# A change to a kernel

A Trainium2 kernel in Tile. Each change is traced through the code before it is run; then its result is given, and at the end why.

## The inputs

From the reference program:

~~~python
D_MODEL = 1024
BATCH = 1
SEQ = 1024
DEPTH = 1
DEC_BATCH = 8
DEC_SEQ = 4
PAST_LEN = 1024
PAGE_SIZE = 128
D_CONV = D_MODEL
CONV_WIDTH = 3
HEAD_DIM = 64
HEADS_PER_GROUP = 8
DILATED_GROUPS = ((128, 1), (512, 4), (2048, 16))
N_GROUPS = 3
D_ATT = HEADS_PER_GROUP * HEAD_DIM
D_QKV = N_GROUPS * D_ATT
D_FF = 4 * D_MODEL
N_BUCKETS = 32
MAX_DISTANCE = 2048
BLOCK = 128
N_MOD = 6
RMS_EPS = 1e-6
ATT_SCALE = HEAD_DIM ** -0.5
PROJ_SIZES = (D_CONV, D_CONV, D_CONV, D_QKV, D_QKV, D_QKV, D_MODEL, D_MODEL)
D_PROJ = 3 * D_CONV + 3 * D_QKV + 2 * D_MODEL
kernel_name = "gated_conv_dilated_swa_hybrid_step"
_drawn_inputs = setup_inputs
def setup_inputs(seed: int = 0) -> dict:
    key = jax.random.key(seed)
    ks = jax.random.split(key, 32)
    f32 = jnp.float32
    def nrm(k, shape, scale=1.0):
        return jax.random.normal(k, shape, f32) * scale
    wb = [min(w, PAST_LEN) for (w, _) in DILATED_GROUPS]
    kv = lambda kk, n: nrm(kk, (DEPTH, DEC_BATCH, n, HEADS_PER_GROUP, HEAD_DIM))
    return {
        "x_prompt": nrm(ks[0], (BATCH, SEQ, D_MODEL)),
        "x_sample": nrm(ks[1], (DEC_BATCH, DEC_SEQ, D_MODEL)),
        "c_prompt": nrm(ks[2], (BATCH, D_MODEL)),
        "c_sample": nrm(ks[3], (DEC_BATCH, D_MODEL)),
        "state_conv": nrm(ks[4], (DEPTH, DEC_BATCH, CONV_WIDTH - 1, D_CONV)),
        "cache_k1": kv(ks[5], wb[0]),
        "cache_v1": kv(ks[6], wb[0]),
        "cache_k2": kv(ks[7], wb[1]),
        "cache_v2": kv(ks[8], wb[1]),
        "cache_k3": kv(ks[9], wb[2]),
        "cache_v3": kv(ks[10], wb[2]),
        "rel_bias": nrm(ks[11], (N_BUCKETS, N_GROUPS * HEADS_PER_GROUP), 0.5),
        "norm1_g": 1.0 + nrm(ks[12], (DEPTH, D_MODEL), 0.02),
        "norm2_g": 1.0 + nrm(ks[13], (DEPTH, D_MODEL), 0.02),
        "w_ada": nrm(ks[14], (DEPTH, D_MODEL, N_MOD * D_MODEL), 0.5 * D_MODEL ** -0.5),
        "b_ada": nrm(ks[15], (DEPTH, N_MOD * D_MODEL), 0.02),
        "w_in": nrm(ks[16], (DEPTH, D_MODEL, D_PROJ), D_MODEL ** -0.5),
        "conv_w": nrm(ks[17], (DEPTH, CONV_WIDTH, D_CONV), CONV_WIDTH ** -0.5),
        "q_norm_g": 1.0 + nrm(ks[18], (DEPTH, HEAD_DIM), 0.02),
        "k_norm_g": 1.0 + nrm(ks[19], (DEPTH, HEAD_DIM), 0.02),
        "w_conv_out": nrm(ks[20], (DEPTH, D_CONV, D_MODEL), D_CONV ** -0.5),
        "w_attn_out": nrm(ks[21], (DEPTH, D_ATT, D_MODEL), D_ATT ** -0.5),
        "w_o": nrm(ks[22], (DEPTH, D_MODEL, D_MODEL), D_MODEL ** -0.5),
        "w_mlp_in": nrm(ks[23], (DEPTH, D_MODEL, D_FF), D_MODEL ** -0.5),
        "w_mlp_out": nrm(ks[24], (DEPTH, D_FF, D_MODEL), D_FF ** -0.5),
    }
def setup_inputs(seed=0):
    import zlib
    import numpy as np
    out = dict(_drawn_inputs(seed))
    spreads = {}
    factors = {'rel_bias': 5.202, 'norm2_g': 6.183, 'q_norm_g': 26.903, 'k_norm_g': 7.802}
    for name, (base, spread) in spreads.items():
        noise = np.random.default_rng([zlib.crc32(name.encode()), seed]).standard_normal(out[name].shape)
        drawn = base * np.exp(spread * noise) if base else spread * noise
        out[name] = __import__('jax').numpy.asarray(drawn.astype(out[name].dtype))
    for name, factor in factors.items():
        out[name] = (out[name] * factor).astype(out[name].dtype)
    return out
~~~

## The kernel

This version passes the check below. Parts that the changes do not touch are left out, as marked.

~~~python
from collections import deque
from contextlib import ExitStack
import numpy as np
import concourse.bass as bass
import concourse.tile as tile
from concourse import mybir
F32 = mybir.dt.float32
F32R = mybir.dt.float32r
AF = mybir.ActivationFunctionType
ALU = mybir.AluOpType
AX = mybir.AxisListType
PSUM = bass.MemoryType.PSUM
DRAM = bass.MemoryType.DRAM
P = 128
T = 1056
NP = 1024
CH = 352
NCH = 3
KD = 8
NPC2 = NP - 2 * CH
H = 264
NPH = NP - 3 * H
N0, N1, N2 = P, 512, 256
ORDER = (1, 2, 0)
NB = 8
NT = 4
HD = 64
EPS = 1e-6
NEG = -1.0e30
LOW = -3.0e38
RW = 383
DIL = (1, 4, 16)
NBLK = 8
NG = 4
NPG, NHF = 34, 5
class Trunk:
    def __init__(self, ctx, tc, t):
        self.tc, self.nc, self.t = tc, tc.nc, t
        pool = lambda **kw: ctx.enter_context(tc.tile_pool(**kw))
        self.cp = pool(name="const", bufs=1)
        self.pg = pool(name="pages", bufs=NPG)
# ... lines 42 to 45 left out
        self.dp = pool(name="scratch", bufs=1, space=DRAM)
        self.bg = deque()
        self.paced = [deque(), deque()]
        self.pause = [0, 0]
# ... lines 50 to 59 left out
    def page(self, name, shape=(P, T), dt=F32):
        return self.pg.tile(list(shape), dt, name=name, tag="pg")
    def half(self, name, shape=(P, 512), dt=F32):
        return self.pg.tile(list(shape), dt, name=name, tag="hf", bufs=NHF)
    def chunk(self, name, shape=(P, CH), dt=F32):
        return self.ck.tile(list(shape), dt, name=name, tag="ck")
    def bank(self, tag):
        tag = {"ada": "s"}.get(tag, tag)
        bufs = {"g": 3, "s": 2}.get(tag, 1)
        return self.pp.tile([P, 512], F32, name="ps_" + tag, tag="ps_" + tag, bufs=bufs)
    def evac(self, out, in_):
        n = 1
        for d in in_.shape[1:]:
            n *= d
        a, d = 0.2 + n / 1120.0, 0.12 + n / 960.0
        if self.act_load + a <= self.dve_load + d:
            self.act_load += a
            self.nc.scalar.copy(out, in_)
        else:
            self.dve_load += d
            self.nc.vector.tensor_copy(out, in_)
    def turn(self, out, in_, ident):
        self.nc.tensor.transpose(out, in_, ident)
    def slot(self):
        due = [f for n, f in self.later if n <= 1]
        self.later = [(n - 1, f) for n, f in self.later if n > 1]
        for f in due:
            f()
        self.credit = min(self.credit + self.rate, 2 * self.rate) if self.bg else 0.0
        before = self.credit
        while self.bg and self.credit > 0:
            try:
                cost = next(self.bg[0])
                if cost is None:
                    break
                self.credit -= cost
            except StopIteration:
                self.bg.popleft()
        self.work = max(0.0, self.work - (before - self.credit))
        for i, lane in enumerate(self.paced):
            self.pause[i] = self.pause[i] - 1 if lane else 0
            while lane and self.pause[i] <= 0:
                try:
                    self.pause[i] += next(lane[0])
                except StopIteration:
                    lane.popleft()
    def flush_later(self):
        while self.later:
            due = [f for n, f in self.later if n <= 1]
            self.later = [(n - 1, f) for n, f in self.later if n > 1]
            for f in due:
                f()
    def need(self, key):
        while key not in self.ready:
            try:
                next(self.bg[0])
            except StopIteration:
                self.bg.popleft()
    def flush_paced(self):
        for lane in self.paced:
            while lane:
                for _ in lane.popleft():
                    pass
    def flush_bg(self):
        while self.bg:
            for _ in self.bg.popleft():
                pass
    def split(self, hi, lo, src, n, hi_on="act", lo_on="dve"):
        nc = self.nc
        if hi_on == "act":
            nc.scalar.copy(hi, src)
        else:
            nc.vector.tensor_copy(hi, src)
        eng = nc.vector if lo_on == "dve" else nc.gpsimd
        eng.tensor_tensor(out=lo, in0=src, in1=hi.bitcast(F32), op=ALU.subtract)
    def wtile(self, name, dt=F32):
        return self.wp.tile([P, 1024], dt, name=name, tag="w", bufs=8)
    def plan_weights(self, srcs):
        self.srcs = srcs
        self.raw, self.wt = {}, {}
        self.nload = self.nprep = 0
        self.prods = deque()
        self.stream = self.products()
        self.nprod = 0
    def load_to(self, i):
        while self.nload <= min(i, len(self.srcs) - 1):
            ws = []
            for src in self.srcs[self.nload]:
                w = self.wtile("wraw")
                self.nc.sync.dma_start(out=w, in_=src)
                ws.append(w)
            self.raw[self.nload] = ws
            self.nload += 1
    def prep_to(self, i, lazy=False):
        while self.nprep <= min(i, len(self.srcs) - 1):
            if len(self.srcs[self.nprep]) == 2:
                return
            self.load_to(self.nprep)
            (w,) = self.raw.pop(self.nprep)
            hi, lo = self.wtile("whi", F32R), self.wtile("wlo", F32R)
            for s in (slice(0, 512), slice(512, 1024)):
                self.nc.scalar.copy(hi[:, s], w[:, s])
            def low(hi=hi, lo=lo, w=w):
                for s in (slice(0, 512), slice(512, 1024)):
                    self.nc.vector.tensor_tensor(out=lo[:, s], in0=w[:, s], in1=hi[:, s].bitcast(F32), op=ALU.subtract)
            if lazy:
                self.later.append((1, low))
            else:
                low()
            del w
            self.wt[self.nprep] = (hi, lo)
            self.nprep += 1
            n = self.nprep
            if n < len(self.srcs) and len(self.srcs[n]) == 1:
                n += 1
            if n < len(self.srcs) and len(self.srcs[n]) == 1:
                self.load_to(n)
    def products(self):
        nc = self.nc
        for i, e in enumerate(self.srcs):
            if len(e) != 2:
                continue
            self.load_to(i)
            r1, r2 = self.raw.pop(i)
            self.nprep = i + 1
            a11, a12, a21, a22 = r1[:, 0:512], r1[:, 512:1024], r2[:, 0:512], r2[:, 512:1024]
            def prod(src):
                w = self.wtile("wprod", F32R)
                self.split(w[:, 0:512], w[:, 512:1024], src, 512)
                self.prods.append(w)
# ... lines 190 to 192 left out
            s1 = self.wtile("ws1")[:, 0:512]
            nc.gpsimd.tensor_tensor(out=s1, in0=a21, in1=a22, op=ALU.add)
            nc.gpsimd.tensor_tensor(out=a21, in0=a11, in1=a21, op=ALU.subtract)
            nc.gpsimd.tensor_tensor(out=a11, in0=s1, in1=a11, op=ALU.subtract)
            nc.gpsimd.tensor_tensor(out=a12, in0=a12, in1=a11, op=ALU.subtract)
            yield
            for a in (s1, a11, a21, a22, a12):
                prod(a)
                yield
    def products_to(self, n):
        while self.nprod < n:
            self.nprod += 1
            next(self.stream, None)
    def pair_job(self, i, fin, after=None):
        nc = self.nc
# ... lines 208 to 210 left out
        for n in range(7):
# ... lines 212 to 215 left out
            if n == 5:
                self.prep_to(i + 1)
            self.products_to(min(n0 + n + 3, self.last_prod))
            w = self.prods.popleft()
            if n == 2:
                self.need("T")
            for p in range(2):
# ... lines 223 to 237 left out
                elif n == 3:
                    nc.vector.tensor_tensor(out=s[p], in0=s[p], in1=ps, op=ALU.add)
                    nc.gpsimd.tensor_tensor(out=z[p], in0=z[p], in1=s[p], op=ALU.add)
                elif n == 4:
                    fin(1, 1, p, z[p], ps, ALU.add, False)
                    nc.vector.tensor_tensor(out=s[p], in0=s[p], in1=ps, op=ALU.add)
                elif n == 5:
                    fin(1, 0, p, s[p], ps, ALU.subtract, True)
                else:
                    fin(0, 1, p, z[p], ps, ALU.add, True)
                self.slot()
            del w
            if after is not None:
                after(n)
    def plain_tiles(self, base, key, consume):
        pre = min(3, NG)
        order = [(i, ch) for ch in range(NCH) for i in range(pre)] + [(i, ch) for i in range(pre, NG) for ch in range(NCH)]
        for i, ch in order:
# ... lines 256 to 258 left out
            self.gemm(ps[:, :CH], self.wt[base + i], range(KD), [(self.xh[k][:, s], self.xl[k][:, s]) for k in range(KD)])
            consume(i, ch, ps)
            if i == NG - 1:
                self.products_to(7 * self.npair + 1 + ch)
            if i < pre:
                if ch == 0:
                    self.prep_to(base + min(i + 1, pre - 1))
                elif ch == 2 and i:
                    self.prep_to(base + min(i + 2, NG - 1))
            elif ch == 0:
                self.prep_to(base + min(i + 1, NG - 1))
            if i == NG - 2 and ch == 2:
                self.load_to(base + NG)
            if ch == 2:
                self.wt.pop(base + i)
            self.slot()
    def operand(self, n, k, p):
        if 2 <= n <= 5:
            i, t = ((0, 0), (1, 1), (0, 1), (1, 0))[n - 2]
            h, l = self.tt[k][i]
            c0 = p * 2 * H + t * H
            if len(h) == 2:
                return h[p][:, t * H:(t + 1) * H], l[p][:, t * H:(t + 1) * H]
            return h[0][:, c0:c0 + H], l[0][:, c0:c0 + H]
        c0 = p * 2 * H + (H if n == 6 else 0)
        k += 4 if n else 0
        return self.xh[k][:, c0:c0 + H], self.xl[k][:, c0:c0 + H]
    def sums(self):
        nc = self.nc
        self.tt = {}
        for k in range(4):
            x = self.xp[k], self.xp[k + 4]
            (b11, b12), (b21, b22) = ([v.rearrange("p (a t n) -> p a t n", a=2, t=2)[:, :, i] for i in range(2)] for v in x)
            nc.vector.tensor_tensor(out=b11, in0=b12, in1=b11, op=ALU.subtract)
            nc.gpsimd.tensor_tensor(out=b12, in0=b22, in1=b12, op=ALU.subtract)
            yield 300
            nc.vector.tensor_tensor(out=b22, in0=b22, in1=b11, op=ALU.subtract)
            yield 300
            nc.gpsimd.tensor_tensor(out=b21, in0=b22, in1=b21, op=ALU.subtract)
            yield 300
            tt = []
            for i, v in enumerate(x):
                w = 2 * H if k == 3 and i == 0 else T
                h, l = [], []
                for c in range(0, T, w):
                    for d, n in ((h, "th"), (l, "tl")):
                        d.append(self.page(n, dt=F32R) if w == T else self.half(n, (P, w), F32R))
                    nc.scalar.copy(h[-1], v[:, c:c + w])
                yield 300
                for j, c in enumerate(range(0, T, w)):
                    nc.vector.tensor_tensor(out=l[j], in0=v[:, c:c + w], in1=h[j].bitcast(F32), op=ALU.subtract)
                tt.append((h, l))
                yield 300
            self.tt[k] = tt
            self.xp[k] = self.xp[k + 4] = None
        self.ready.add("T")
    def gemm(self, ps, w, blocks, ops, mid=None):
        hi, lo = w
        seq = []
        for b, (xh, xl) in zip(blocks, ops):
            s = slice(b * P, (b + 1) * P)
            seq += [(hi[:, s], xh), (hi[:, s], xl), (lo[:, s], xh)]
        n = len(seq)
        for i, (a, x) in enumerate(seq):
            if i == n // 2 and n > 12:
                self.slot()
                if mid is not None:
                    mid()
            self.nc.tensor.matmul(ps, a, x, start=(i == 0), stop=(i == n - 1))
    def sumsq_mm(self, ss, ones, sqh, sql, start, stop):
        self.nc.tensor.matmul(ss, ones, sqh, start=start, stop=False)
        self.nc.tensor.matmul(ss, ones, sql, start=False, stop=stop)
    def neg_rstd(self, out, ss, tmp, r0, eps_ap, eps):
        self.rstd_a(ss, tmp, r0, eps_ap)
        self.rstd_b(out, ss, tmp, r0, eps)
    def rstd_a(self, ss, tmp, r0, eps_ap):
        nc = self.nc
        nc.scalar.activation(tmp, ss, AF.Ln, bias=eps_ap)
        nc.scalar.activation(r0, tmp, AF.Exp, scale=-0.5)
        nc.scalar.activation(tmp, r0, AF.Square, scale=float(0.5 ** 0.5))
    def rstd_b(self, out, ss, tmp, r0, eps):
        nc = self.nc
        nc.vector.scalar_tensor_tensor(out=tmp, in0=ss, scalar=eps, in1=tmp, op0=ALU.add, op1=ALU.mult)
        nc.vector.scalar_tensor_tensor(out=out, in0=tmp, scalar=1.5, in1=r0, op0=ALU.subtract, op1=ALU.mult)
    def modulate(self, c, src, r, mul_t, add_t, out, y):
        nc = self.nc
        n = NPC2 if c == 2 else CH
        for step in range(KD + 3):
            k = step - 3
            if 0 <= k:
                hi, lo = out(k)
                eng = nc.gpsimd if k % 2 else nc.vector
                eng.tensor_tensor(out=lo, in0=y(k), in1=hi.bitcast(F32), op=ALU.subtract)
            k = step - 2
            if 0 <= k < KD:
                nc.scalar.copy(out(k)[0], y(k))
            k = step - 1
            if 0 <= k < KD:
                w = y(k)
# ... lines 358 to 361 left out
                if c == 2:
                    v = w[:, n:CH].rearrange("p (b t) -> p b t", t=NT)
                    for tt, op in ((mul_t, ALU.mult), (add_t, ALU.add)):
                        nc.vector.tensor_tensor(
                            out=v, in0=v, in1=tt[:, k, 1:9].unsqueeze(2).to_broadcast([P, NB, NT]), op=op)
            k = step
            if k < KD and r is not None:
                nc.vector.tensor_tensor(out=y(k), in0=src(k), in1=r, op=ALU.mult)
            yield
    def start(self):
        nc, t = self.nc, self.t
        c = self.cp
        self.cT = c.tile([P, KD, 32], F32, name="cT")
        nc.sync.dma_start(out=self.cT, in_=t["cT"])
        self.xp = xp = [self.page("x") for _ in range(KD)]
        def load_x(ch):
            s = slice(ch * CH, (ch + 1) * CH)
            for k in range(KD):
                nc.sync.dma_start(out=xp[k][:, s], in_=t["xT"][:, k, s])
        nc.scalar.preload_act_table_set("sigmoid_and_others")
        load_x(0)
        self.ident = c.tile([P, P], F32, name="ident")
# ... lines 384 to 386 left out
        self.vec = vec = c.tile([P, 128], F32, name="vec")
# ... lines 388 to 397 left out
        eps = c.tile([P, 2], F32, name="eps")
# ... lines 399 to 401 left out
        self.ones_r = c.tile([P, P], F32R, name="ones_r")
# ... lines 403 to 411 left out
        self.blk_r = c.tile([P, P], F32R, name="blk_r")
        nc.vector.tensor_copy(self.blk_r, blk)
        self.qkg = c.tile([P, 2], F32, name="qkg")
        nc.vector.tensor_scalar(self.qkg[:, 0:1], vec[:, 88:89], -1.0, None, op0=ALU.mult)
        nc.vector.tensor_scalar(self.qkg[:, 1:2], vec[:, 89:90], -8.0, None, op0=ALU.mult)
        self.modT = c.tile([P, 48, 9], F32, name="modT")
        self.mul1 = c.tile([P, KD, 9], F32, name="mul1")
        def stats(ch):
            s = slice(ch * CH, (ch + 1) * CH)
            ss = self.bank("ada")[:, :CH]
            for k in range(KD):
                sq = self.chunk("sq")
                nc.scalar.activation(sq, xp[k][:, s], AF.Square)
                nc.tensor.matmul(ss, one, sq, start=(k == 0), stop=(k == KD - 1))
                if k % 2:
                    yield 300
            tmp, r0, r = self.chunk("ln"), self.chunk("r0"), self.chunk("r")
            self.neg_rstd(r, ss, tmp, r0, eps[:, 0:1], 1024 * EPS)
            yield 300
            for k in range(KD):
                nc.vector.tensor_tensor(out=xp[k][:, s], in0=xp[k][:, s], in1=r, op=ALU.mult)
                if k % 2:
                    yield 300
        def apply(ch):
            s = slice(ch * CH, (ch + 1) * CH)
            for k, _ in enumerate(self.modulate(ch, None, None, self.mul1, self.add1,
                                                lambda k: (self.xh[k][:, s], self.xl[k][:, s]),
                                                lambda k: xp[k][:, s])):
                if k % 2:
                    yield 300
        def rest():
            yield from apply(1)
            self.ready.add(("xn", 1))
            yield from stats(2)
            yield from apply(2)
            self.ready.add(("xn", 2))
            nc.scalar.preload_act_table_set("sigmoid_and_others")
        def run(g, n=1 << 30):
            for _ in range(n):
                if next(g, self) is self:
                    return
        run(stats(0))
        ada = self.ada(0, wada)
        run(ada, 1)
        st1 = stats(1)
        run(st1, 5)
        run(ada)
        self.mod_mul(self.mul1, 8, self.g1)
        self.add1 = self.modT[:, 0:8, :]
        del wada, ada
        self.xh = [self.page("xh", dt=F32R) for _ in range(KD)]
        self.xl = [self.page("xl", dt=F32R) for _ in range(KD)]
        self.prep_to(0)
        run(apply(0))
        self.ready.add(("xn", 0))
        run(st1, 1)
        self.bg.append(st1)
        self.bg.append(rest())
        self.bg.append(self.bias_rows())
        self.bg.append(self.sums())
    def mod_mul(self, out, t0, g):
        nc = self.nc
        nc.vector.tensor_scalar(out, self.modT[:, t0:t0 + 8, :], -32.0, -32.0, op0=ALU.mult, op1=ALU.add)
        nc.vector.tensor_tensor(out=out, in0=out, in1=g.unsqueeze(2).to_broadcast([P, KD, 9]), op=ALU.mult)
    def ada_loads(self, r, ks):
        ws = {}
        for k in ks:
            for h in range(2):
                w = self.page("wada", (P, 1024))
                self.nc.sync.dma_start(
                    out=w, in_=self.t["w_ada"][k * P:(k + 1) * P, r * 2048 + h * 1024:r * 2048 + (h + 1) * 1024])
                ws[k, h] = w
        return ws
    def ada(self, r, ws=None):
        nc = self.nc
        acc = self.bank("o" if r else "ada")
        for k in range(KD):
            if r:
                ws = None
                ws = self.ada_loads(r, [k])
                yield 5
            for c in range(4):
                nc.tensor.matmul(
                    acc[32 * c:32 * c + 32, :], self.cT[:, k, :], ws[k, c // 2][:, (c % 2) * 512:(c % 2 + 1) * 512],
                    start=(k == 0), stop=(k == KD - 1), tile_position=(0, 32 * c))
            if k % 4 == 3 and not r:
                yield 1
        ws = None
        m = self.page("ada_m", (P, 512))
        nc.vector.tensor_copy(m, acc)
        tr = self.bank("pt")
        yield 1
        for b in range(4):
            self.turn(tr[:, b * P:(b + 1) * P], m[:, b * P:(b + 1) * P], self.ident)
        v = tr.rearrange("p (b c x) -> p c b x", b=4, x=32)
        for c in range(4):
            j = r * 16 + c * 4
            nc.vector.tensor_tensor(
                out=self.modT[:, j:j + 4, :], in0=v[:, c, :, 0:9],
                in1=self.b_ada[:, j:j + 4].unsqueeze(2).to_broadcast([P, 4, 9]), op=ALU.add)
        yield 1
    def bias_loads(self):
        nc, t = self.nc, self.t
        rel = self.sm.tile([96, 24], F32, name="rel", tag="rel", bufs=1)
        nc.sync.dma_start(out=rel, in_=t["rel4"][0:96])
        mk = self.page("mk", (8, 384))
        nc.sync.dma_start(out=mk, in_=t["row_mask"])
        oh = self.page("oh", (96, 384))
        nc.sync.dma_start(out=oh, in_=t["row_onehot"])
        self.bias_in = rel, mk, oh
    def bias_rows(self):
        nc = self.nc
        rel, mk, oh = self.bias_in
        self.z = [self.dp.tile([8, P * RW], F32, name=f"z{g}") for g in range(3)]
        rows = self.dp.tile([3, 8, 384], F32, name="rows")
        for g in range(3):
            ps = self.bank("o")
            nc.tensor.matmul(ps[0:8, 0:384], rel[32 * g:32 * g + 32, 8 * g:8 * g + 8], oh[32 * g:32 * g + 32, :],
                             start=True, stop=True)
            rw = self.page("rw", (8, 384))
            nc.vector.tensor_tensor(out=rw, in0=ps[0:8, 0:384], in1=mk, op=ALU.add)
            nc.sync.dma_start(out=rows[g], in_=rw)
            del rw, ps
            yield 1000
        self.bias_in = None
        del rel, mk, oh
        for g in range(3):
            src = rows[g]
            nc.sync.dma_start(
                out=self.z[g].rearrange("h (i y) -> h i y", y=RW),
                in_=src[:, 0:RW].unsqueeze(1).to_broadcast([8, P, RW]))
            yield 1000
    def load_bias(self, g, j):
        nc = self.nc
        z = self.z[g]
        W = 256 if g < 2 else 128
        b = self.half("bias", (P, 2, 256))
        if g < 2:
            for hh in range(2):
                o = (2 * j + hh) * P * RW + 127
                nc.sync.dma_start(out=b[:, hh, :], in_=bass.AP(tensor=z.tensor, offset=z.offset + o, ap=[[RW - 1, P], [1, 256]]))
        else:
            nc.gpsimd.memset(b[:, :, 0:W], NEG)
            for hh in range(2):
                for q in range(2):
                    o = (2 * j + hh) * P * RW + 255
                    nc.sync.dma_start(out=b[64 * q:64 * q + 64, hh, 64 * q:64 * q + 64],
                                      in_=bass.AP(tensor=z.tensor, offset=z.offset + o, ap=[[RW - 1, 64], [1, 64]]))
        return b
    def perm(self, page, g, c):
        n0 = c * CH
        n = NPC2 if c == 2 else CH
        if g == 0:
            return page[:, n0:n0 + n], None
        d = DIL[g]
        L = NP // d
        a0 = n0 // d
        return page[:, 0:NP].rearrange("p (r a) -> p r a", r=d)[:, :, a0:a0 + n // d], d
    def put(self, page, g, c, fn):
        n = NPC2 if c == 2 else CH
        dst, d = self.perm(page, g, c)
        if d is None:
            fn(dst, slice(0, n), None)
        else:
            fn(dst, slice(0, n), d)
        if c == 2:
            fn(page[:, NP:T], slice(n, CH), None)
# ... lines 579 to 581 left out
        def load(i):
            raw = raws[i] = self.page("ybr", (P, 3, CH))
            for x in range(3 if i < 2 else 2):
                nc.sync.dma_start(out=raw[:, x], in_=self.yb_d[3 * i + x][:, ch * CH:(ch + 1) * CH])
        def work(i):
            raw = raws.pop(i)
            h, l = self.page("ybh", (P, 3, CH), F32R), self.page("ybl", (P, 3, CH), F32R)
            for x in range(3 if i < 2 else 2):
                self.split(h[:, x], l[:, x], raw[:, x], CH, lo_on="pool" if x % 2 else "dve")
                out.append((h[:, x], l[:, x]))
            if i < 2:
                load(i + 1)
                self.later.append((2, lambda: work(i + 1)))
# ... lines 595 to 597 left out
    def qk_epilogue(self, is_k, g, j, c, ps, st):
# ... lines 599 to 606 left out
        self.split(sqh, sql, sq, CH, hi_on="dve")
        def stats():
            ss = self.bank("ss")[:, :CH]
            self.sumsq_mm(ss, self.blk_r, sqh, sql, True, True)
            r0 = self.chunk("r0")
            self.rstd_a(ss, sq, r0, self.eps[:, 1:2])
            self.later.append((1, lambda: scale(ss, r0)))
        def scale(ss, r0):
            self.rstd_b(r0, ss, sq, r0, 64 * EPS)
            nc.vector.scalar_tensor_tensor(
                out=qc, in0=qc, scalar=self.qkg[:, is_k:is_k + 1], in1=r0, op0=ALU.mult, op1=ALU.mult)
            if c == 2:
                self.later.append((1, finish))
        def finish():
# ... lines 621 to 629 left out
            if is_k:
                w = (P, 512, NP)[g]
                self.later.append((3, lambda: nc.sync.dma_start(out=self.t["k_out"][g][j], in_=qn[:, NP - w:T])))
        self.later.append((3, stats))
    def store_v(self, g, j, page):
        def f():
            o = self.t["v_out"][g]
            if g == 1:
                self.nc.sync.dma_start(
                    out=o[j, :, 0:512].rearrange("p (r a) -> p r a", r=4),
                    in_=page[:, 0:NP].rearrange("p (r a) -> p r a", r=4)[:, :, P:2 * P])
                self.nc.sync.dma_start(out=o[j, :, 512:544], in_=page[:, NP:T])
            elif g == 0:
                self.nc.sync.dma_start(out=o[j], in_=page[:, NP - P:T])
            else:
                self.nc.sync.dma_start(out=o[j], in_=page)
        self.later.append((3, f))
    def v_epilogue(self, g, j, c, ps, st):
        if c == 0:
            st["v"] = self.page("v")
        def cp(dst, s, d):
            a = ps[:, s]
            if d is not None:
                a = a.rearrange("p (a r) -> p r a", r=d)
            self.evac(dst, a)
        self.put(st["v"], g, c, cp)
        if c == 2:
            self.store_v(g, j, st["v"])
    def conv_h(self, m):
        u = self.u = [self.page("u", (P, NP + 2)) for _ in range(2)]
        us = self.us = [self.sm.tile([P, NB, 6], F32, name="us", tag="us", bufs=2) for _ in range(2)]
# ... lines 661 to 663 left out
        def fin(mi, t, p, a, ps, op, last):
            for dst, sl, four in self.parts(mi, t, p):
                x, y = a[:, sl], ps[:, sl]
                if four:
                    x, y = (v.rearrange("p (b t) -> p b t", t=NT) for v in (x, y))
                self.nc.vector.tensor_tensor(out=dst, in0=x, in1=y, op=op)
        return fin
    def parts(self, mi, t, p):
        c0 = 2 + (2 * p + t) * H
        n = NPH if t and p else H
        yield self.u[mi][:, c0:c0 + n], slice(0, n), False
        if n < H:
            yield self.us[mi][:, :, 2:6], slice(n, H), True
    def conv_c(self, m):
        nc = self.nc
        self.y = [None, None]
        def fin(mi, t, p, a, ps, op, last):
            if not last:
                b = self.chunk("ps_t")[:, :H]
            else:
                b = a
            nc.vector.tensor_tensor(out=b, in0=a, in1=ps, op=op)
            for dst, sl, four in self.parts(mi, t, p):
                x = b[:, sl]
                if four:
                    x = x.rearrange("p (b t) -> p b t", t=NT)
                nc.gpsimd.tensor_tensor(out=dst, in0=dst, in1=x, op=ALU.mult)
        for i in range(2):
            for a in range(3):
# ... lines 693 to 713 left out
    def conv_b(self, m):
        nc = self.nc
        def fin(mi, t, p, a, ps, op, last):
# ... lines 717 to 722 left out
            def mul():
                y = self.y[mi][:, c0:c0 + H]
                nc.gpsimd.tensor_tensor(out=y, in0=y, in1=b, op=ALU.mult)
            if last or mi:
                mul()
            else:
                self.later.append((3, mul))
        def store(i):
            nc.sync.dma_start(out=self.yb_d[m + i], in_=self.y[i])
            self.y[i] = None
# ... lines 733 to 735 left out
    def keep_gate(self, i, g):
        self.nc.scalar.activation(g, g, AF.Sigmoid)
        self.later.append((2, lambda: self.nc.sync.dma_start(out=self.gate_d[i], in_=g)))
    def gate(self, i, c, ps, st):
        if c == 0:
            st["g"] = self.page("graw")
        g = st["g"]
        self.evac(g[:, c * CH:(c + 1) * CH], ps[:, :CH])
        if c == 2:
            del st["g"]
            self.later.append((3, lambda: self.keep_gate(i, g)))
    def gates(self, i):
        gs = [self.page("graw") for _ in range(2)]
        def fin(mi, t, p, a, ps, op, last):
            c0 = (2 * p + t) * H
            self.nc.vector.tensor_tensor(out=gs[mi][:, c0:c0 + H], in0=a, in1=ps, op=op)
        for j, g in enumerate(gs):
            self.later.append((15 + j, lambda j=j, g=g: self.keep_gate(i + j, g)))
        return fin
    def attn_tiles(self, g):
        if g < 2:
            d = DIL[g]
            L = NP // d
# ... lines 759 to 768 left out
    def add_unit(self, g, j, q, k, v):
        u = dict(g=g, j=j, q=q, k=k, v=v, bias=self.bias, vt=None, O=None, st=None)
        tiles = self.attn_tiles(g)
        for i, tl in enumerate(tiles):
            self.items.append((u, tl, i == 0, i == len(tiles) - 1, i))
            self.work += 650 + 570 * tl[2]
        self.work += 600
    def values(self, u):
        nc, v = self.nc, u["v"]
        u["vt"] = vt = self.page("vt", (P, 8, P))
        for h in range(2):
            b = self.bank("pt")
            for i in range(4):
                self.turn(b[:, i * P:(i + 1) * P], v[:, (4 * h + i) * P:(4 * h + i + 1) * P], self.ident)
            self.evac(vt[:, 4 * h:4 * h + 4, :], b.rearrange("p (i f) -> p i f", i=4))
            del b
            yield None
    def sample_values(self, u):
        g, j = u["g"], u["j"]
        b = self.bank("pt")
        self.turn(b[0:32, 0:P], u["v"][:, NP:T], self.ident)
        self.evac(self.vnew[32 * g:32 * g + 32, j * P:(j + 1) * P], b[0:32, 0:P])
    def attention(self):
        st = {}
        s1 = s2 = last = None
        while True:
            it = self.items.popleft() if self.items else None
            if last is not None:
# ... lines 797 to 804 left out
            if it is None and s1 is None and s2 is None:
                if self.done:
                    break
                yield None
                continue
            if it is not None:
                if it[2]:
                    if it[0]["bias"] is None:
                        it[0]["bias"] = self.load_bias(it[0]["g"], it[0]["j"])
                    yield from self.values(it[0])
                self.att_scores(it, st)
                yield 650.0
# ... lines 817 to 834 left out
    def att_scores(self, it, st):
# ... lines 836 to 839 left out
        N = nk * P
        ps = [self.bank("s") for _ in range(2)]
        S = self.half("S")
        if u["st"] is None:
            u["st"] = self.sm.tile([P, 2, 2, 8], F32, name="st", tag="st", bufs=3)
        mx, sm = (u["st"][:, x, :, it[4]] for x in range(2))
        ng = self.sm.tile([P, 2], F32, name="ng", tag="ng", bufs=3)
# ... lines 847 to 859 left out
    def att_tr(self, it, st):
        nk = it[1][2]
        S = st[id(it)]
        ps = self.bank("pt")
        for hh in range(2):
            for kt in range(nk):
                c = hh * nk + kt
                self.turn(
                    ps[:, c * P:(c + 1) * P], S[:, hh * 256 + kt * P:hh * 256 + (kt + 1) * P], self.ident)
        self.evac(S[:, 0:2 * nk * P], ps[:, 0:2 * nk * P])
    def att_pv(self, it, st):
# ... lines 871 to 874 left out
        S = st.pop(id(it))
# ... lines 876 to 913 left out
    def decode(self, g):
        nc, t = self.nc, self.t
        qs, ks = self.samp
        N = (P, 512, 256)[g]
# ... lines 918 to 923 left out
        rel4 = self.sm.tile([P, 24], F32, name="rel4", tag="rel4", bufs=1)
# ... lines 925 to 933 left out
        ps = self.bank("pt")
        nc.tensor.matmul(ps[:, 0:N], lm, oh[:, 0:N], start=True, stop=True)
        nc.vector.tensor_tensor(out=bd, in0=ps[:, 0:N], in1=bd, op=ALU.add)
        yield 1
        ps = self.bank("pt")
        nc.tensor.matmul(ps[:, 0:32], lm, oh[:, N:N + 32], start=True, stop=True)
        for Q in range(2):
            nc.vector.tensor_tensor(out=new[:, Q], in0=ps[:, 0:32], in1=new[:, Q], op=ALU.add)
        del ps
        yield 1
        def kv(shape, srcs):
            ws = []
            for src in srcs:
                w = self.page("kv", shape)
                nc.sync.dma_start(out=w, in_=src)
                ws.append(w)
            return ws
# ... lines 951 to 963 left out
        def vload(Q, x):
            bs = [slice(4 * Q + 2 * i, 4 * Q + 2 * i + 2) for i in range(2)]
            src = {0: lambda b: t["v1"][b], 1: lambda b: t["v2"][b, :, x], 2: lambda b: t["v3"][b, x * P:(x + 1) * P]}[g]
            return kv((P, 2, 512), [src(b).rearrange("b p f -> p b f") for b in bs])
# ... lines 968 to 970 left out
        for Q in range(2):
            ws = kload(Q, 0)
            qp = self.page("dq")
            qb = qp[:, 0:512].rearrange("p (j c m) -> p j c m", j=4, c=4)
            nc.gpsimd.memset(qp[:, 0:512], 0.0)
            for j in range(4):
                for hh in range(2):
# ... lines 978 to 982 left out
            mx = self.sm.tile([P, 8], F32, name="mx", tag="mx", bufs=2)
# ... lines 984 to 1028 left out
            for x in range(nv):
# ... lines 1030 to 1034 left out
                for c in range(4):
                    if x == 0:
                        nc.tensor.matmul(ps[32 * c:32 * c + 32, :], pn[:, 32 * c:32 * c + 32], self.vnew,
                                         start=True, stop=False, tile_position=(0, 32 * c))
                for c in range(4):
                    nc.tensor.matmul(ps[32 * c:32 * c + 32, :], pt[:, x * P + 32 * c:x * P + 32 * c + 32],
                                     vs[c // 2][:, c % 2], start=(x > 0), stop=True, tile_position=(0, 32 * c))
                if x:
                    nc.vector.tensor_tensor(out=acc, in0=ps, in1=acc, op=ALU.add)
# ... lines 1044 to 1051 left out
    def sample_merge(self):
        nc = self.nc
        wk = self.sm.tile([P, 12], F32, name="wk2", tag="wk2", bufs=1)
        for Q in range(2):
            d = self.dst[:, 3 * Q:3 * Q + 3]
            M = wk[:, 0:1]
            nc.vector.tensor_reduce(M, d[:, :, 64], AX.X, ALU.max)
            nc.vector.tensor_scalar(wk[:, 1:4], d[:, :, 64], M, None, op0=ALU.subtract)
            nc.scalar.activation(wk[:, 1:4], wk[:, 1:4], AF.Exp)
            nc.vector.tensor_tensor(out=wk[:, 4:7], in0=wk[:, 1:4], in1=d[:, :, 65], op=ALU.mult)
# ... lines 1062 to 1081 left out
    def merge(self, j):
# ... lines 1083 to 1090 left out
        nc.vector.tensor_tensor(out=M[:, 0], in0=M[:, 0], in1=mm[2], op=ALU.max)
        nc.vector.tensor_tensor(out=wk[:, :, 0], in0=wk[:, :, 0], in1=M[:, 0:1].to_broadcast([P, 3, 16]), op=ALU.subtract)
        nc.scalar.activation(wk[:, :, 0], wk[:, :, 0], AF.Exp)
        nc.vector.tensor_tensor(out=wk[:, :, 1], in0=wk[:, :, 0], in1=wk[:, :, 1], op=ALU.mult)
# ... lines 1095 to 1103 left out
        for g in range(3):
# ... lines 1105 to 1113 left out
            else:
                nc.gpsimd.tensor_tensor(out=acc, in0=acc, in1=o, op=ALU.add)
            del o
            yield 1
# ... lines 1118 to 1123 left out
    def run(self):
        nc, t, c = self.nc, self.t, self.cp
        self.samp = [c.tile([P, 12, 32], F32, name=f"samp{i}") for i in range(2)]
        self.vnew = c.tile([96, 512], F32, name="vnew")
        self.uo = c.tile([P, KD, 18], F32, name="uo")
        self.os = c.tile([P, 4, 32], F32, name="os")
        self.dst = c.tile([P, 6, 66], F32, name="dst")
        self.oh, self.ol = {}, {}
        self.npair = 0
        self.x1_d = self.dp.tile([KD, P, T], F32, name="x1_d")
        self.hid_d = self.dp.tile([4 * NBLK, P, T], F32, name="hid_d")
        self.o_d = [self.dp.tile([4, P, NP], F32, name=f"o_d{g}") for g in range(3)]
        self.st_d = [self.dp.tile([4, 2, 2, NP], F32, name=f"st_d{g}") for g in range(3)]
        self.w_d = self.dp.tile([4, 3, 2, NP], F32, name="w_d")
        self.yb_d = self.dp.tile([KD, P, T], F32, name="yb_d")
        self.gate_d = self.dp.tile([16, P, T], F32, name="gate_d")
        w_in = t["w_in"]
        jobs, srcs = [], []
        def add(job, *slabs):
            jobs.append(job)
            srcs.append(slabs)
# ... lines 1145 to 1179 left out
        self.flush_bg()
        self.flush_later()
        nc.scalar.preload_act_table_set("natural_log_exp_and_others")
        self.tt = None
        self.bg.append(self.attention())
        st = {}
        yc = {}
        for ji in range(ji, nb):
            kd, g, j = jobs[ji]
            for ch in range(NCH):
# ... lines 1190 to 1199 left out
                if ch == 0:
                    self.prep_to(ji + 1)
                    if kd == "k":
                        self.bias = self.load_bias(g, j)
                if kd == "v" and ch == 2:
                    self.add_unit(g, j, st["q"], st["k"], st["v"]["v"])
                    st = {}
                    if (g, j) == units[-1]:
                        self.done = True
                        self.rate = 1500.0
                    else:
# ... lines 1211 to 1220 left out
        def sig(i, ch):
            p = self.chunk("sg")
            nc.sync.dma_start(out=p, in_=self.gate_d[i][:, ch * CH:(ch + 1) * CH])
            sgs.append(p)
# ... lines 1225 to 1228 left out
        for n, (ch, m) in enumerate(seq):
# ... lines 1230 to 1233 left out
            ps = self.bank("g")
            self.gemm(ps[:, :CH], self.wt.pop(base + n), range(KD), yc[ch], mid=lambda: self.prep_to(base + n + 2))
            if n % 3 == 0:
                mcp = self.page("mc", (P, 3, CH))
# ... lines 1238 to 1253 left out
        for n, (m, ch) in enumerate(seq):
# ... lines 1255 to 1272 left out
            if x == 0 and ch == 0:
                self.prep_to(base + i + 1)
            if x == 1 and ch == 2:
                self.wt.pop(base + i)
# ... lines 1277 to 1281 left out
        def load_x1():
            if len(x1) < KD:
                x = self.page("x1")
                nc.sync.dma_start(out=x, in_=t["xT"][:, len(x1), :])
                x1.append(x)
# ... lines 1287 to 1292 left out
        nc.scalar.preload_act_table_set("natural_log_exp_and_others")
        self.xp = x1
        self.ready.discard("T")
        self.rate = 600.0
        sss = [self.bank(b)[:, :CH] for b in ("ss", "pt", "o")]
        def project(i, m, ch):
# ... lines 1299 to 1301 left out
            self.gemm(ps[:, :CH], self.wt[i], range(KD), [(mixh[k, ch], mixl[k, ch]) for k in range(KD)],
                      mid=lambda: self.prep_to(i + 2, True))
            self.residual(x1[m], ps, gate1, m, ch)
            self.later.append((2, lambda: nc.sync.dma_start(out=self.x1_d[m][:, s], in_=x1[m][:, s])))
            sq = self.chunk("sq")
            def f():
                nc.scalar.activation(sq, x1[m][:, s], AF.Square)
                self.later.append((1, g))
            def g():
                sqh, sql = self.chunk("sqh", dt=F32R), self.chunk("sql", dt=F32R)
                self.split(sqh, sql, sq, CH, hi_on="dve", lo_on="pool")
                self.later.append((4, lambda: self.sumsq_mm(sss[ch], self.ones_r, sqh, sql, m == 0, m == KD - 1)))
            self.later.append((1, f))
            self.slot()
        for chs in ((0, 1), (2,)):
# ... lines 1317 to 1321 left out
            def tail(ch):
# ... lines 1323 to 1336 left out
                if ch == 2:
                    yield from self.sums()
            self.later.append((7, lambda chs=chs, tail=tail: self.bg.extend(tail(ch) for ch in chs)))
            for m in range(KD):
# ... lines 1341 to 1344 left out
        def hidden(i, ch, ps):
            if ch == 0:
                hp[i] = self.page("hid")
            y = self.chunk("rl")
            nc.scalar.activation(y, ps[:, :CH], AF.Relu)
            nc.scalar.activation(hp[i][:, ch * CH:(ch + 1) * CH], y, AF.Square)
            if ch == 2:
                self.later.append((2, lambda: keep(i)))
        def keep(i):
            nc.sync.dma_start(out=self.hid_d[i], in_=hp.pop(i))
        def hidden2(i):
            for j in range(2):
                hp[i + j] = self.page("hid")
                self.later.append((15 + j, lambda j=j: keep(i + j)))
            def fin(mi, t, p, a, ps, op, last):
                c0 = (2 * p + t) * H
                b = a if last else self.chunk("ps_t")[:, :H]
                nc.vector.tensor_tensor(out=b, in0=a, in1=ps, op=op)
                nc.scalar.activation(b, b, AF.Relu)
                nc.scalar.activation(hp[i + mi][:, c0:c0 + H], b, AF.Square)
            return fin
        raw, hid = {}, {}
        def fetch(m):
            if m < 4 * NBLK:
                raw[m] = self.page("hraw")
                nc.sync.dma_start(out=raw[m], in_=self.hid_d[m])
        def cut(m):
            if m < 4 * NBLK:
                h, l = hid[m] = self.page("hh", dt=F32R), self.page("hl", dt=F32R)
                self.split(h, l, raw.pop(m), T)
        y1 = []
        def load_y1(n):
            for _ in range(n):
                y = self.page("y1")
                nc.sync.dma_start(out=y, in_=self.x1_d[len(y1)])
                y1.append(y)
# ... lines 1381 to 1395 left out
        def copy(n):
            for _ in range(n):
                next(copies, None)
# ... lines 1399 to 1428 left out
    def residual(self, x, ps, gate, m, c):
# ... lines 1430 to 1434 left out
        if c == 2:
            tmp = self.sm.tile([P, NB, NT], F32, name="rs", tag="rs", bufs=2)
# ... lines 1437 to 1441 left out
    def cache_copies(self):
        t = self.t
        for a, b in (("k1T", "sk1"), ("v1", "sv1"), ("k2T", "sk2"), ("v2", "sv2"), ("k3T", "sk3"), ("v3", "sv3")):
            for i in range(NB):
                self.nc.sync.dma_start(out=t[b][i], in_=t[a][i])
                yield
def _bucket(dist):
    d = np.asarray(dist, np.int64)
    ratio = np.maximum(d, 1).astype(np.float32) / np.float32(16)
    large = 16 + (np.log(ratio).astype(np.float32) / np.float32(np.log(2048 / 16)) * np.float32(16)).astype(np.int32)
    return np.where(d < 16, d, np.minimum(large, 31))
# ... lines 1453 to 1508 left out
_IN = [
# ... lines 1510 to 1517 left out
_OUT = [
# ... lines 1519 to 1524 left out
def _slabs(w, mt):
    k, m = w.shape[0] // P, w.shape[1] // P
    a = w.reshape(k, P, m, P).transpose(2, 1, 0, 3)
    if mt > 1:
        a = a.reshape(m // mt, mt, P, k, P).transpose(0, 2, 1, 3, 4)
    return a.reshape(m // mt, P, mt * k * P)
def _layout(i):
# ... lines 1532 to 1545 left out
    vec[:, 88] = np.tile(i["q_norm_g"].reshape(HD), 2)
    vec[:, 89] = np.tile(i["k_norm_g"].reshape(HD), 2)
# ... lines 1548 to 1550 left out
    d["rel4"] = np.tile(i["rel_bias"], (4, 1))
# ... lines 1552 to 1559 left out
    def kT(a):
        return a.reshape(NB, -1, 4, P).transpose(0, 3, 2, 1)
# ... lines 1562 to 1599 left out
def build(tc, t):
    t = dict(t)
    for n in "kv":
        t[n + "_out"] = [t.pop(f"{n}_out{g}") for g in range(3)]
    with ExitStack() as ctx:
        k = Trunk(ctx, tc, t)
        with tc.manual_schedule():
            k.run()
def kernel(**inputs):
# ... lines 1609 to 1613 left out
    for name, shape in _IN:
        t[name] = nc.dram_tensor("in_" + name, shape, F32, kind="ExternalInput").ap()
    for name, shape in _OUT:
        t[name] = nc.dram_tensor("out_" + name, shape, F32, kind="ExternalOutput").ap()
# ... lines 1618 to 1622 left out
~~~

## The check

Each version is built for the chip and then run in the instruction-level simulator with its race detector on. The run must end, and the outputs must be finite and agree with the reference within bounds. A version can fail by a data race, a semaphore race, a deadlock, NaN or inf, wrong values, a read of memory that it has not written, or a refusal by the build. The simulator fills memory that was never written with NaN and refuses most reads of bytes that still belong to an earlier tile. Tile gives a tile its slot at its first write; tiles of one tag take their slots in the order in which the code first writes them, while other ready work may be reordered; a deadlock over slots is found when the kernel is built.

## Change 1, to the kernel above

~~~diff
--- before.py
+++ after.py
@@ -286,16 +286,24 @@
     def sums(self):
         nc = self.nc
         self.tt = {}
-        for k in range(4):
+        def quarters(k):
+            return [v.rearrange("p (a t n) -> p a t n", a=2, t=2)[:, :, i] for v in (self.xp[k], self.xp[k + 4]) for i in range(2)]
+        for step in range(6):
+            if step < 4:
+                b11, b12, b21, b22 = quarters(step)
+                nc.vector.tensor_tensor(out=b11, in0=b12, in1=b11, op=ALU.subtract)
+                nc.gpsimd.tensor_tensor(out=b12, in0=b22, in1=b12, op=ALU.subtract)
+                yield 300
+            if 1 <= step < 5:
+                b11, b12, b21, b22 = quarters(step - 1)
+                nc.vector.tensor_tensor(out=b22, in0=b22, in1=b11, op=ALU.subtract)
+                yield 150
+                nc.gpsimd.tensor_tensor(out=b21, in0=b22, in1=b21, op=ALU.subtract)
+                yield 150
+            k = step - 2
+            if k < 0:
+                continue
             x = self.xp[k], self.xp[k + 4]
-            (b11, b12), (b21, b22) = ([v.rearrange("p (a t n) -> p a t n", a=2, t=2)[:, :, i] for i in range(2)] for v in x)
-            nc.vector.tensor_tensor(out=b11, in0=b12, in1=b11, op=ALU.subtract)
-            nc.gpsimd.tensor_tensor(out=b12, in0=b22, in1=b12, op=ALU.subtract)
-            yield 300
-            nc.vector.tensor_tensor(out=b22, in0=b22, in1=b11, op=ALU.subtract)
-            yield 300
-            nc.gpsimd.tensor_tensor(out=b21, in0=b22, in1=b21, op=ALU.subtract)
-            yield 300
             tt = []
             for i, v in enumerate(x):
                 w = 2 * H if k == 3 and i == 0 else T
@@ -440,9 +448,12 @@
                 if k % 2:
                     yield 300
         def rest():
-            yield from apply(1)
+            st2 = stats(2)
+            for c in apply(1):
+                yield c
+                yield next(st2)
             self.ready.add(("xn", 1))
-            yield from stats(2)
+            yield from st2
             yield from apply(2)
             self.ready.add(("xn", 2))
             nc.scalar.preload_act_table_set("sigmoid_and_others")
@@ -454,21 +465,21 @@
         ada = self.ada(0, wada)
         run(ada, 1)
         st1 = stats(1)
-        run(st1, 5)
+        run(st1)
         run(ada)
         self.mod_mul(self.mul1, 8, self.g1)
         self.add1 = self.modT[:, 0:8, :]
         del wada, ada
         self.xh = [self.page("xh", dt=F32R) for _ in range(KD)]
         self.xl = [self.page("xl", dt=F32R) for _ in range(KD)]
-        self.prep_to(0)
-        run(apply(0))
+        self.prep_to(0, True)
+        ap0 = apply(0)
+        run(ap0, 1)
+        self.flush_later()
+        run(ap0)
         self.ready.add(("xn", 0))
-        run(st1, 1)
-        self.bg.append(st1)
         self.bg.append(rest())
         self.bg.append(self.bias_rows())
-        self.bg.append(self.sums())
     def mod_mul(self, out, t0, g):
         nc = self.nc
         nc.vector.tensor_scalar(out, self.modT[:, t0:t0 + 8, :], -32.0, -32.0, op0=ALU.mult, op1=ALU.add)
@@ -532,9 +543,10 @@
             nc.vector.tensor_tensor(out=rw, in0=ps[0:8, 0:384], in1=mk, op=ALU.add)
             nc.sync.dma_start(out=rows[g], in_=rw)
             del rw, ps
-            yield 1000
+            yield 300
         self.bias_in = None
         del rel, mk, oh
+        yield from self.sums()
         for g in range(3):
             src = rows[g]
             nc.sync.dma_start(
~~~

### Trace

1. The diff, hunk by hunk.
 - `sums`: three-stage loop over `step in range(6)`. Touches the `xp` pages, `th`/`tl` in tag "pg" (34 slots), and halves in "hf" (5 slots). Four 300 yields per trip become 150s in stage two.
 - `rest`: `st2 = stats(2)` is interleaved with `apply(1)`. Touches the "ps_s" bank (tag "s", 2 bufs), the chunk tag, and `xp` columns of ch 1 and 2.
 - `start`: `run(st1)` runs to its end before `run(ada)`. `prep_to(0, True)` defers `low` (tag "w", 8 slots), and `flush_later` comes after one yield of `ap0`. `st1` and `sums` leave `bg`.
 - `bias_rows`: yields 300, and runs `sums` after `del rel, mk, oh`, before the z DMAs.

2. `sums` by hand.
 - Step 0: first stage for k=0.
 - Step 1: first stage k=1, second stage k=0.
 - Step 2: first k=2, second k=1, then the split for k=0.
 - Step 3: first k=3, second k=2, split k=1.
 - Step 4: second k=3, split k=2.
 - Step 5: split k=3.
 Every k gets its three stages in order, and `range(6)` ends exactly after k=3.

3. Is the unpacking right? The comprehension runs v outermost, i innermost: `xp[k]` i=0, i=1, then `xp[k+4]` i=0, i=1. That is b11, b12, b21, b22, as before. The arithmetic is unchanged: b11 = b12−b11, b12 = b22−b12 (old b22), and then b22 = b22−new b11, b21 = new b22−b21. The old b22 is read by the GpSimd line one stage before VectorE overwrites it. Those are two engines on one tile, and Tile's access history orders them, so the wider spacing costs nothing.

4. Could `quarters` read a `None`? `self.xp[k] = None` is executed at step k+2, while `quarters(k)` is called at steps k and k+1. The partner `xp[k+4]` follows the same schedule. No call finds `None`. The free name `k` in the generator does not reach `quarters`, which has its own parameter.

5. Are pages held longer? The names b11 to b22 stand for k+1's pages, which are live anyway, or k=3's at the end. So the peak inside `sums` stays: 16 `xh`/`xl` pages, plus at k=2 four `xp`, eight `tt` and four new, 32 in all. At k=3 it is 16+2+12+2 = 32, with four halves of five.

6. `rest`: does `next(st2)` run out? `modulate` yields KD+3 = 11 times, and `apply` yields at odd indices 1, 3, 5, 7, 9: five trips. `stats` yields 4+1+4 = 9 times. Five `next` calls end after `neg_rstd`, and four remain for `yield from st2`. No `StopIteration` arises. `("xn", 1)` is added after the for loop exhausts `apply(1)`, so index 10 (low part of k=7) is issued. `apply(2)` still starts after all of `st2`, so its `xp` columns are already scaled by `r`. The local `c` in `rest` shadows nothing that `rest` reads.

7. PSUM for `stats`. `run(ada, 1)` holds one "s" bank, and `st1`'s `ss` takes the second. `st1` now finishes and frees it. Later `st2` takes one "s" bank; the printed users of "s" in that phase are only the stats generators, since `bias_rows` uses "o" and gates use "g". Two slots suffice. Chunk r is held across yields as before; the chunk bufs are in left-out lines.

8. `prep_to(0, True)`: is `lo` written before any matmul reads it? `low` is appended to `later` with count 1. `run(ap0, 1)` issues modulate steps 0 and 1, and then `flush_later` runs `low`. Matmuls reading `wt[0]` come only in later GEMMs. Slots in "w": raw 0, hi, up to two further raw slabs, lo: five of eight, so the late first write of `wlo` finds a slot. Raw 0 is kept alive by `low`'s reads until then.

9. `bias_rows`: is anything freed too late or read too early? The last readers of `mk` and `oh` are issued before `sums` begins, so they add nothing to 32. The z DMAs read `rows`, a DRAM tile that Tile tracks. `load_bias` reads `self.z` in the printed loop, after `self.flush_bg()`, which exhausts the generator. `need("T")` advances `bg[0]`; `rest` comes before `bias_rows`, so T is reached in order.

10. The page question: `sums` now comes earlier; can it meet too many `graw` pages? Two beside the peak of 32 fit in 34, three do not. `plain_tiles` keeps three `graw` live through its early tiles; each is released about five `slot` calls after its last column. With two slots per tile, `graw` 0 goes at slot 18, 1 at slot 20, 2 at slot 22. On printed costs, `rest` is 1500+2700+1500 = 5700 and the bias rows 900. Within `sums`, the last `tl` of k=2 is first written after 5700, hence past 12300.

11. Step 10 in numbers: at 600 per slot (the value the code sets later for the MLP phase), 12300 is passed at slot 21, when only `graw` 2 and 3 are live: 34 of 34. T then completes past 13800, at slot 24, before the first pair job's pages. A rate clearly above 615 would ask for a 35th page and block in the build. The initial rate stands in left-out lines, so this place remains unsettled by a narrow margin rather than shown to fail.

12. The second caller, `tail`, uses `yield from self.sums()` after `modulate`. Its `self.xp = x1` is the same list, and the page peak is the same as with the old loop. ScalarE table sets for Ln/Exp beside Sigmoid change in order only; the Trainium skill's ScalarE page says the compiler back end puts a load before every activation that needs one.

13. Weighing: arithmetic, readiness keys, `lo`'s write and the DRAM rows all close. The riskiest new access is the `tl` page of k=2 taken earlier in the plain tiles; the printed release `self.later.append((2, lambda: ...dma_start(...)))` in `keep_gate` bounds it if the rate is near 600. The forecast is a pass, with a slot deadlock at build as the one remaining alternative.

Verdict before the run: it passes the check (chance of passing: 71 in 100).

### Result

The version passed the check.

## Why change 1 passed

A near version deadlocked:

~~~text
DeadlockException: Deadlock detected!
Tile ps_o_835 (needed by I-836, InstMatmult from kernel.py::541) is waiting for a slot of tag 'ps_o' (without tag= or offset=, a tile's tag is its name) of pool 'psum' (bufs=1); all of that tag's slots are held by ps_o_811.
Tile tl_747 (needed by I-762, InstTensorTensor from kernel.py::317) is waiting for a slot of tag 'pg' of pool 'pages' (bufs=34); all of that tag's slots are held by graw_469, graw_526, mk_173, oh_175, th_648, th_665, th_686, th_703, th_742, th_746, tl_649, tl_666, tl_687, tl_704, tl_743, x_102, x_103, x_99, xh_323, xh_324, xh_325, xh_326, xh_327, xh_328, xh_329, xh_330, xl_331, xl_332, xl_333, xl_334, xl_335, xl_336, xl_337, xl_338.
[cut]
~~~

From that version to this one:

~~~diff
--- before.py
+++ after.py
@@ -480,5 +480,4 @@
         self.ready.add(("xn", 0))
         self.bg.append(rest())
-        self.bg.append(self.sums())
         self.bg.append(self.bias_rows())
     def mod_mul(self, out, t0, g):
@@ -545,7 +544,8 @@
             nc.sync.dma_start(out=rows[g], in_=rw)
             del rw, ps
-            yield 1000
+            yield 300
         self.bias_in = None
         del rel, mk, oh
+        yield from self.sums()
         for g in range(3):
             src = rows[g]
~~~

The tight place is the second `tl` of `k` = 2 in `sums`. The near version's message counts it exactly. The 34 "pg" slots held are 16 `xh`/`xl`, 3 `x`, 6 `th`, 5 `tl`, 2 `graw`, `mk` and `oh`, and `tl_747` would be the 35th. There `self.bg.append(self.sums())` stood before `self.bg.append(self.bias_rows())`, so the last readers of `mk` and `oh` came later than that `tl`. The message also shows the bias matmul waiting for `ps_o_811`. The VectorE add that would free it, and later release `mk`, first writes `rw`, another "pg" page, which the code writes after `tl_747`; tiles of one tag are first written in that order, so the add stays behind I-762, which waits for the slot.

In the passing version `yield from self.sums()` stands after the three `rw` adds and `del rel, mk, oh`. The two pages can then be released by work already issued. The same point needs 31 pages, leaving three slots for `graw`.

The rule is from the code and the message: a tag has only its `bufs` slots, here 34, and a page whose last reader itself waits behind the waiting write cannot supply one. Moving only one of the two differing hunks is not run. A deadlock found in the build reaches no chip.

The trace in hindsight. The forecast was right. Step 9 decided it: `mk` and `oh` are finished before `sums` begins. False steps:
- 1, "Four 300 yields per trip become 150s": two do.
- 5, "32 in all": the message lists three `x` pages at that `tl`, not four, so 3+12+16 = 31. Its k=3 "32" likewise recounts to 1+12+2+16 = 31 under the same release.
- 10, "three do not": 31+3 = 34 fit.
- 11, "34 of 34": with two `graw`, 33. Its "A rate clearly above 615 would ask for a 35th page" falls with the 32: by step 10's releases at most three `graw` are live at once, and 31+3 = 34.

Step 11 also guessed the rate of 600 from the MLP phase, the line that sets it being left out; step 7 left the chunk bufs unseen. The pass settles step 11's doubt about a slot deadlock.

To carry over. When a background job that takes many pages of one tag is moved, count the tag's slots at its peak, including pages held for another queued job whose last reader is issued later.
